# A change to a kernel

A Trainium2 kernel in Tile for eight cores. Each change is traced through the code before it is run; then its result is given, and at the end why.

## The inputs

From the reference program:

~~~python
D_MODEL = 1024
BATCH = 1
SEQ = 512
DEPTH = 1
GRID_W = 64
CTX_LEN = 256
F32 = jnp.float32
NORM_EPS = 1e-6
HG_HEADS = 4
HG_HEAD_DIM = 128
HG_WIDTH = HG_HEADS * HG_HEAD_DIM
HG_CHUNK = 32
HG_EXP_CLIP = 30.0
AT_HEADS = 8
AT_KV_HEADS = 2
AT_HEAD_DIM = 64
AT_GROUP = AT_HEADS // AT_KV_HEADS
AT_Q_BLOCK = 128
ROPE_THETA = 10000.0
HY_WIDTH = 512
HY_EMB_DIM = 33
HY_BANDS = (HY_EMB_DIM - 1) // 2
HY_FILTER_WIDTH = 64
HY_INNER = 2
HY_FAST_DECAY = 0.3
HY_SLOW_DECAY = 1.5
HY_TARGET = 1e-2
D_FF = 2816
SPLIT_SIZES = (HG_WIDTH, HG_WIDTH, HG_WIDTH, HG_WIDTH, HG_WIDTH,
               AT_HEADS * AT_HEAD_DIM, AT_KV_HEADS * AT_HEAD_DIM, AT_KV_HEADS * AT_HEAD_DIM,
               3 * HY_WIDTH, 3 * D_MODEL)
D_IN = sum(SPLIT_SIZES)
SPLIT_POINTS = tuple(sum(SPLIT_SIZES[:i + 1]) for i in range(len(SPLIT_SIZES) - 1))
kernel_name = "hybrid_dit_hgrn2_gqa_hyena_ctxprefix"
~~~

The reference program's inputs, by name, type and shape, before any split over the cores:

~~~text
x: bfloat16 [1, 512, 1024]
c: bfloat16 [1, 1024]
ctx: bfloat16 [1, 256, 1024]
c_ctx: bfloat16 [1024]
w_ada: bfloat16 [1, 1024, 6144]
b_ada: bfloat16 [1, 6144]
g_pre_mix: bfloat16 [1, 1024]
g_post_mix: bfloat16 [1, 1024]
g_pre_ffn: bfloat16 [1, 1024]
g_post_ffn: bfloat16 [1, 1024]
w_in: bfloat16 [1, 1024, 7936]
hg_lower_bounds: bfloat16 [1, 2, 512]
hg_norm: bfloat16 [1, 128]
q_norm: bfloat16 [1, 64]
k_norm: bfloat16 [1, 64]
hy_conv_w: bfloat16 [1, 3, 1536]
hy_conv_b: bfloat16 [1, 1536]
hy_w1: bfloat16 [1, 33, 64]
hy_b1: bfloat16 [1, 64]
hy_wi: bfloat16 [1, 2, 64, 64]
hy_bi: bfloat16 [1, 2, 64]
hy_freq: bfloat16 [1, 64]
hy_w_last: bfloat16 [1, 64, 1024]
hy_bias: bfloat16 [1, 512]
w_oa: bfloat16 [1, 512, 1024]
w_ob: bfloat16 [1, 512, 1024]
w_oc: bfloat16 [1, 512, 1024]
w_out: bfloat16 [1, 1024, 1024]
w_up: bfloat16 [1, 1024, 5632]
ffn_conv_w: bfloat16 [1, 3, 5632]
ffn_conv_b: bfloat16 [1, 5632]
w_down: bfloat16 [1, 2816, 1024]
~~~

## The kernel

This version passes the check below. Parts that the changes do not touch are left out, as marked.

~~~python
import math
import ml_dtypes
import numpy as np
import concourse.bass as bass
from concourse import mybir
F32 = mybir.dt.float32
BF = mybir.dt.bfloat16
U8 = mybir.dt.uint8
AF = mybir.ActivationFunctionType
OP = mybir.AluOpType
GROUPS = [list(range(8))]
EPS = 1e-6
L = 512
ds = bass.ds
def input_shard_spec():
    c8 = ("core_a", "core_b", "hbm")
    return {
        "w_oa": (None, None, c8),
        "w_ob": (None, None, c8),
        "w_oc": (None, None, c8),
        "w_down": (None, c8, None),
    }
def _tables():
# ... lines 24 to 41 left out
    dft = np.stack([np.cos(ang), np.sin(ang)], axis=1)
# ... lines 43 to 45 left out
    col = np.tile(np.arange(64), rows).astype(np.float32)
# ... lines 47 to 89 left out
def kernel(tc, ins, outs, dbg=None):
    nc = tc.nc
    T = {k: nc.inline_tensor(v, name="tab_" + k) for k, v in _tables().items()}
# ... lines 93 to 101 left out
    ):
        def S(name, shape, dt=BF):
            return sb.tile(list(shape), dt, name=name)
        def temps(tag, bufs):
            return lambda name, shape, dt=BF: wk.tile(list(shape), dt, name=name, tag=tag, bufs=bufs)
        VH, VT, VY = temps("th", 4), temps("ta", 5), temps("ty", 4)
        def banks(tag, bufs):
            return lambda shape, dt=F32: psp.tile(list(shape), dt, name=tag, tag=tag, bufs=bufs)
        PA, PS, PC = banks("pa", 2), banks("ps", 2), banks("pc", 2)
        PB = lambda shape, dt=F32: PS([128, 1024], F32)
        def gather(dst, src_, stream, whole=None):
            with tc.collective(
                replica_groups=GROUPS, shared_outs=[dst if whole is None else whole], sems=1, stream=stream
            ) as cc:
                n = cc.remote_dma_broadcast_einops(dst, src_, remote_sem=cc.sems[0], repeat="R p f -> S p R f")
                cc.wait_inc(cc.sems[0], n, acquire=[dst if whole is None else whole])
        def dump(name, ap):
            if dbg is not None:
                dbg(nc, name, ap)
        ident = S("ident", [128, 128])
        VA = S("VA", [16, 128])
        VB = S("VB", [10, 128])
        VB2 = S("VB2", [28, 128])
        vh = S("vh", [128, 28], F32)
        VC = S("VC", [4, 64])
        VC2 = S("VC2", [17, 64])
        VD = S("VD", [8, 384])
# ... lines 129 to 135 left out
        wxv = S("wxv", [128, 8, 128])
# ... lines 137 to 143 left out
        cf = S("cf", [128, 12 + 128], F32)
        wl = S("wl", [64, 2, 64])
        decay = S("decay", [128, 4, 64], F32)
        cb = S("cb", [128, 512 + 1024])
        dft = S("dft", [128, 4, 2, L])
# ... lines 149 to 161 left out
        def load(out_, in_, lag=2):
            d = sp.dma_start(out=out_, in_=in_)
            if len(big) >= lag:
                tc.add_manual_dep(
                    d.ins,
                    big[-lag].ins.name,
                    mybir.DependencyInfo(mybir.DependencyClass.Sync, mybir.DependencyReason.DATA),
                    reason="few loads in flight",
                )
            big.append(d)
# ... lines 172 to 187 left out
        def win(out_, col, n):
            load(out_, w_in[:, :, ds(col, n)])
# ... lines 190 to 208 left out
        sp.dma_start(
            out=wl[:],
            in_=ins["hy_w_last"][0].rearrange("a (g c) -> a g c", g=2)[:, :, ds(pid * 64, 64)],
        )
        sp.dma_start(out=decay[:], in_=T["decay"][:, :, ds(pid * 64, 64)])
        win(w5[:, :, 3, :], hh * 128 + 2048, 128)
        win(wv[:, :, 0:128], hh * 128 + 1536, 128)
# ... lines 216 to 220 left out
        for q in range(2):
            load(dft[:, 2 * q : 2 * q + 2], T["dft"][:, 2 * q : 2 * q + 2, :, :])
        win(wxv[:, :, 0:64], pid * 64 + 3840, 64)
        win(wxv[:, :, 64:128], pid * 64 + 4352, 64)
        for g in range(3):
            win(wg[:, :, g, :], pid * 128 + 4864 + 1024 * g, 128)
# ... lines 227 to 250 left out
        dve.memset(epst[:], EPS)
        PSc = S("PSc", [128, 4, 257], F32)
        pe_ = PSc[:].rearrange("p (a b) c -> p a b c", b=2)
        dve.memset(pe_[:, :, 0, 256:257], 1.0)
        dve.memset(pe_[:, :, 1, 0:1], 1.0)
        zero1 = S("zero1", [128, 1], F32)
        dve.memset(zero1[:], 0.0)
        perm = cb[:, 0:512].rearrange("p (a b) -> p a b", a=4)
        sel = cb[:, 512:1536].rearrange("p (j g b) -> p j g b", j=2, g=4)
        quarter = S("quarter", [128, 4, 128])
        pool.memset(quarter[:], 0.0)
        for g in range(4):
            pool.memset(quarter[:, g, 32 * g : 32 * g + 32], 1.0)
        gate = [None]
        inphase = []
        def order(inst, after):
            tc.add_manual_dep(
                inst.ins,
                after.ins.name,
                mybir.DependencyInfo(mybir.DependencyClass.NoSync, mybir.DependencyReason.DATA),
                reason="table",
            )
        def phase(setname):
            g = act.preload_act_table_set(setname)
            for i_ in inphase:
                order(g, i_)
            inphase.clear()
            inphase.append(g)
            gate[0] = g
        def ACT(*a, **k):
            r = act.activation(*a, **k)
            if gate[0] is not None:
                order(r, gate[0])
            inphase.append(r)
            return r
        def sigmoids(f, k, z):
            n_ = z.shape[-1]
            t_ = wk.tile([128, 2, 256], F32, name="tnh", tag="ty", bufs=4)
            tv_ = t_[:] if len(z.shape) == 3 else t_[:, 0, :]
            ACT(tv_, z, AF.Tanh, scale=0.5)
            dve.tensor_scalar(f, tv_, 0.5, 0.5, OP.mult, OP.add)
            act.activation(k, tv_, AF.Identity, bias=half[:], scale=-0.5)
        def rstd_from(out_ap, in_ap, n):
            ACT(out_ap, in_ap, AF.Ln, bias=epst[0 : out_ap.shape[0], :], scale=1.0 / n)
            ACT(out_ap, out_ap, AF.Exp, scale=-0.5)
        gate[0] = g0
        inphase.append(g0)
        with tc.high_priority():
# ... lines 299 to 301 left out
            dve.tensor_tensor_reduce(
                sq[0:96, 512:1024], xo[:, 512:1024], xo[:, 512:1024], 1.0, 0.0, OP.mult, OP.add, ssq[:, 1:2]
            )
            rs = S("rs", [96, 1], F32)
            nv = S("nv", [96, 1], F32)
            drs = S("drs", [96, 96])
            dve.tensor_tensor(nv[:], ssq[:, 0:1], ssq[:, 1:2], OP.add)
            rstd_from(rs[:], nv[:], 1024)
            phase("silu_and_others")
            drsi = dve.tensor_scalar(drs[:], ident[0:96, 0:96], rs[:], None, OP.mult)
            xt = S("xt", [128, 2, 4, 96])
            xa = x[:].rearrange("p a c -> p (a c)").rearrange("p (g r k t) -> p g r k t", g=2, r=8, k=4)
            for g in range(2):
                b = PA([128, 4, 96])
                for k in range(4):
                    c0 = g * 512 + k * 128
                    pe.matmul(b[:, k, :], xo[:, c0 : c0 + 128], drs[:], start=True, stop=True)
                if g == 0:
                    dve.tensor_copy(xt[:, g], b[:])
                else:
                    act.copy(xt[:, g], b[:])
            def xgather(g):
                gather(xa[:, g].rearrange("p r k t -> p r (k t)"), xt[:, g].rearrange("p k t -> p (k t)"), "x%d" % g, xa[:, g])
            xgather(0)
        with tc.high_priority():
            bk = PA([128, 16], BF)
            pe.transpose(bk[:], VA[:], ident[0:16, 0:16])
            src = S("src", [128, 8, 2])
            ACT(src[:].rearrange("p k s -> p s k"), bk[:].rearrange("p (s k) -> p s k", s=2), AF.Silu)
            bk = PA([128, 10], BF)
            pe.transpose(bk[:], VB[:, :], ident[0:10, 0:10])
            vb = S("vb", [128, 10], F32)
            dve.tensor_copy(vb[:], bk[:])
# ... lines 335 to 341 left out
            modi = dve.tensor_tensor(
                mod[:],
                b[:].rearrange("p (j s) -> p j s", s=2),
                vb[:, 8:10].unsqueeze(2).to_broadcast([128, 2, 2]),
                OP.add,
            )
            mall = S("mall", [128, 16, 2], F32)
            gather(mall[:].rearrange("p (r j) s -> p r (j s)", r=8), mod[:].rearrange("p j s -> p (j s)"), "ada", mall[:])
        modp = S("modp", [128, 4], F32)
        pi = pool.tensor_copy(modp[:], mod[:].rearrange("p j s -> p (j s)"))
        with tc.high_priority(), tc.issue_after(pi.ins):
            xgather(1)
        gs1 = S("gs1", [128, 8, 2], F32)
        with tc.high_priority():
            dve.scalar_tensor_tensor(
                gs1[:], mall[:, 8:16, :], 1.0, vb[:, 0:8].unsqueeze(2).to_broadcast([128, 8, 2]), OP.add, OP.mult
            )
            hx = S("hx", [128, 8, 768])
            for k in range(8):
                xk = xa[:, k // 4, :, k % 4, :]
                lastd = dve.tensor_scalar(
                    hx[:, k, 0:512].rearrange("p (r t) -> p r t", r=8),
                    xk[:, :, 0:64],
                    gs1[:, k, 0:1],
                    mall[:, k, 0:1],
                    OP.mult,
                    OP.add,
                )
                xc_ = hx[:, k, 512:768].rearrange("p (r t) -> p r t", r=8)
                if k % 2:
                    act.activation(xc_, xk[:, :, 64:96], AF.Identity, bias=mall[:, k, 1:2], scale=gs1[:, k, 1:2])
                else:
                    pool.tensor_scalar(xc_, xk[:, :, 64:96], gs1[:, k, 1:2], mall[:, k, 1:2], OP.mult, OP.add)
        dump("hx", hx[:])
        def proj(out_ap, lhs, rhs):
            for k in range(8):
                pe.matmul(out_ap, lhs(k), rhs(k), start=k == 0, stop=k == 7)
        own = lambda k: hx[:, k, ds(th * 256, 256)]
        oth = lambda k: hx[:, k, ds(256 - th * 256, 256)]
        ctxr = lambda k: hx[:, k, 512:768]
        allx = lambda k: hx[:, k, 0:512]
        bk = PC([128, 4], BF)
        order(pe.transpose(bk[0:64, 0:4], VC[:, :], ident[0:4, 0:4]), lastm)
        vc = S("vc", [64, 4], F32)
        order(dve.tensor_copy(vc[:], bk[0:64, 0:4]), modi)
        frs = S("frs", [64, 1], F32)
        dve.tensor_scalar(frs[:], vc[:, 3:4], 1.0 / (2 * math.pi), None, OP.mult)
        order(dve.tensor_copy(hw1[:], hw1b[:]), modi)
        order(dve.tensor_copy(hwi[:], hwib[:]), modi)
        MAGIC = 12582912.0
        hall = S("hall", [64, 8, 64])
        curs = [zT[:]]
        def fstep(j):
            cur = curs[0]
            b = PC([64, 64])
            pe.matmul(b[:], hw1[:] if j == 0 else hwi[:, j - 1, :], cur, start=True, stop=True)
            y = wk.tile([64, 64], F32, name="fy", tag="fy", bufs=2)
            yi = dve.tensor_scalar(y[:], b[:], vc[:, j : j + 1], frs[:], OP.add, OP.mult)
            kf = wk.tile([64, 64], F32, name="fk", tag="fk", bufs=1)
            dve.tensor_scalar(kf[:], y[:], MAGIC, MAGIC, OP.add, OP.subtract)
            dve.tensor_tensor(y[:], y[:], kf[:], OP.subtract)
            h_ = S("fh%d" % j, [64, 64], F32 if j < 2 else BF)
            ACT(h_[:], y[:], AF.Sin, scale=2 * math.pi * (1 - 1e-6))
            curs[0] = h_[:]
            if j == 2:
                gather(hall[:], curs[0], "filt")
        for j in range(3):
            fstep(j)
# ... lines 410 to 412 left out
        def alt(tile_ap, m, lo, hi, slot_stride=256):
            base = tile_ap[:, 0, lo:hi]
            return bass.AP(
                base.tensor, base.offset, [list(base.ap[0]), [2 * m, (hi - lo) // (2 * m)], [slot_stride + m, 2], [1, m]]
            )
        b = PA([128, 2, 256])
        for g in range(2):
            proj(b[:, g, :], lambda k: w5[:, k, 1 + g, :], own)
        sigmoids(Tf[:], Kt[:], b[:])
        b = PC([128, 2, 256])
        for g in range(2):
            proj(b[:, g, :], lambda k: w5[:, k, 1 + g, :], ctxr)
        fc = VH("fc", [128, 2, 256], F32)
        kc = VH("kc", [128, 2, 256], F32)
        sigmoids(fc[:], kc[:], b[:])
        bq = PA([128, 256])
        proj(bq[:], lambda k: w5[:, k, 0, :], own)
        q0 = S("q0", [128, 256])
        dve.tensor_copy(q0[:], bq[:])
        dve.tensor_tensor(Qt[:, 0, :], bq[:], Tf[:, 1, :], OP.mult)
        dve.tensor_tensor(Qt[:, 1, :], bq[:], Tf[:, 0, :], OP.mult)
        K0 = S("K0", [128, 256])
        dve.tensor_tensor(K0[:], Kt[:, 0, :], Kt[:, 1, :], OP.add)
        AT = S("AT", [128, 6, 256])
        atdiag = bass.AP(AT[:].tensor, AT[:].offset, [list(AT[:].ap[0]), [384, 2], [1, 128]])
        b = PA([128, 2, 128])
        for c in range(2):
            pe.matmul(b[:, c, :], K0[:, c * 128 : c * 128 + 128], q0[:, c * 128 : c * 128 + 128], start=True, stop=True)
        dve.tensor_copy(atdiag, b[:])
        Tms = [Tf]
        def level(l):
            Tm = Tms[0]
            m = 1 << l
            nb = 256 // m
            if l < 7:
                b = PA([128, 2, 128])
                for c in range(2):
                    for e in range(2):
                        pe.matmul(
                            b[:, c, :].rearrange("p (a e m) -> p a e m", e=2, m=m)[:, :, e, :],
                            Kt[:, 1 - e, c * 128 : c * 128 + 128],
                            Qt[:, e, c * 128 : c * 128 + 128].rearrange("p (a e m) -> p a e m", e=2, m=m)[:, :, e, :],
                            start=True,
                            stop=True,
                        )
            else:
                b = PA([128, 2, 128])
                pe.matmul(b[:, 0, :], Kt[:, 0, 0:128], Qt[:, 1, 128:256], start=True, stop=True)
                pe.matmul(b[:, 1, :], Kt[:, 1, 128:256], Qt[:, 0, 0:128], start=True, stop=True)
            kv = alt(Kt[:], m, 0, 256)
            qv = alt(Qt[:], m, 0, 256)
            t0 = Tm[:, 0, 0:1]
            pstep = list(t0.ap[0])
            kt_in = bass.AP(t0.tensor, t0.offset + 1, [pstep, [2, nb // 2], [nb - 1, 2], [0, m]])
            qt_in = bass.AP(t0.tensor, t0.offset + nb + 1, [pstep, [2, nb // 2], [-nb - 1, 2], [0, m]])
            dve.tensor_tensor(qv, qv, qt_in, OP.mult)
            if l < 7:
                pool.tensor_tensor(kv, kv, kt_in, OP.mult)
                dve.copy_predicated(
                    atdiag, mask[:, l, :].unsqueeze(1).to_broadcast([128, 2, 128]), b[:]
                )
                Tn = S("T%d" % (l + 1), [128, 2, nb // 2], F32)
                tv = Tm[:].rearrange("p s (a e) -> p s a e", e=2)
                dve.tensor_tensor(Tn[:], tv[:, :, :, 0], tv[:, :, :, 1], OP.mult)
                Tms[0] = Tn
            else:
                act.copy(AT[:, 0, 128:256], b[:, 0, :])
                act.copy(AT[:, 1, 0:128], b[:, 1, :])
        level(0)
        b = PC([128, 256])
        proj(b[:], lambda k: w5[:, k, ds(2 - th, 1), :].rearrange("p a c -> p (a c)"), oth)
        fo = VH("fo", [128, 256], F32)
        ko = VH("ko", [128, 256], F32)
# ... lines 486 to 502 left out
        for i, n in enumerate((128, 128, 96)):
            load(wdn[0:n, i, :], ins["w_down"][0, i * 128 : i * 128 + n, :])
        t1 = PS([128, 2, 512])
        t2 = PS([128, 2, 512])
        bqa, bkx = t1[:, 0, 0:256], t1[:, 1, :]
        bkc = t2[0:64, 0, 0:256]
        bk = PC([128, 20], BF)
        bt = PC([128, 5])
        for hf_ in range(2):
            hp = slice(hf_ * 64, hf_ * 64 + 64)
            pe.transpose(bk[hp, 0:15], VC2[0:15, :], ident[0:15, 0:15])
            pe.matmul(bt[hp, 0:4], VC2[:, :], ident[0:17, 1 + hf_ : 11 + hf_ : 3], start=True, stop=True)
            pe.matmul(bt[hp, 4:5], VC2[:, :], ident[0:17, 15 + hf_ : 16 + hf_], start=True, stop=True)
        v2 = S("v2", [128, 15], F32)
        wx0 = S("wx0", [128, 5], F32)
        act.copy(v2[:], bk[:, 0:15])
        act.copy(wx0[:], bt[:])
        hyd, qn, kn = (v2[:, i : i + 1] for i in (12, 13, 14))
# ... lines 521 to 550 left out
        for s in range(2):
            dve.tensor_tensor(kzr[:, s, :], kz[:, 0:512], ropek[:, s, :], OP.mult)
        level(3)
        vall = S("vall", [128, 6, 192])
        def vt(i2):
            b = PC([128, 2, 192])
            for i in range(2):
                t0 = (i2 * 2 + i) * 128
                for k in range(8):
                    pe.matmul(b[:, i, :], hx[:, k, t0 : t0 + 128], wv[:, k, :], start=k == 0, stop=k == 7)
            act.copy(vall[:, 2 * i2 : 2 * i2 + 2, :], b[:])
        vt(0)
        level(4)
        bsq = t2[:, 1, 0:256]
        pe.matmul(bsq, bones[:], sqq[:], start=True, stop=True)
        t3 = PS([128, 1024])
        pe.matmul(t3[:, 0:512], ones[0:64, :], sqk[:, 0:512], start=True, stop=True)
        pe.matmul(t3[:, 512:768], ones[0:64, :], sqk[:, 512:768], start=True, stop=True)
        rq = VT("rq", [128, 256], F32)
        rk = S("rk", [128, 768], F32)
        rstd_from(rq[:], bsq, 64)
        rstd_from(rk[:], t3[:, 0:768], 64)
        vt(1)
        level(5)
        t4 = PS([128, 2, 512])
        for s in range(2):
            pe.matmul(t4[:, 0, 0:256], perm[:, s, :], qzr[:, s, :], start=s == 0, stop=s == 1)
        qrT = S("qrT", [128, 256])
        dve.tensor_tensor(qrT[:], t4[:, 0, 0:256], rq[:], OP.mult)
        krT = S("krT", [128, 768])
        t5 = PS([128, 1024])
        for s in range(2):
            pe.matmul(t5[:, 0:512], perm[0:64, 2 + s, :], kzr[:, s, :], start=s == 0, stop=s == 1)
        pe.matmul(t5[:, 512:768], perm[0:64, 2, :], kz[:, 512:768], start=True, stop=True)
        dve.tensor_tensor(krT[:], t5[:, 0:768], rk[:], OP.mult)
        vt(2)
        vtok = vall[:, :, 0:128]
        zb = zero1[:].to_broadcast([128, 256])
        def scan_suffix(slot, f):
            dve.tensor_tensor_scan(PSc[:, slot, 0:256][:, ::-1], f[:, ::-1], zb, 1.0, OP.mult, OP.add)
        def scan_prefix(slot, f):
            dve.tensor_tensor_scan(PSc[:, slot, 1:257], f, zb, 1.0, OP.mult, OP.add)
        scan_suffix(0, fc[:, 0, :])
        scan_prefix(1, fc[:, 1, :])
        scan_suffix(2, fo[:])
        scan_prefix(3, fo[:])
        Kc = S("Kc", [128, 2, 256])
        Ko = S("Ko", [128, 2, 256])
        pool.tensor_tensor(Kc[:, 0, :], kc[:, 0, :], PSc[:, 0, 1:257], OP.mult)
        pool.tensor_tensor(Kc[:, 1, :], kc[:, 1, :], PSc[:, 1, 0:256], OP.mult)
        pool.tensor_tensor(Ko[:, 0, :], ko[:], PSc[:, 2, 1:257], OP.mult)
        pool.tensor_tensor(Ko[:, 1, :], ko[:], PSc[:, 3, 0:256], OP.mult)
        cq = S("cq", [128, 2], F32)
        dve.scalar_tensor_tensor(
            cq[:], tht[:, ::-1], PSc[:, 2, 0:1], tht[:], OP.mult, OP.add
        )
        level(6)
        b = PC([128, 4, 128])
        for i in range(4):
            pe.matmul(b[:, i, :], hall[:, 2 * i : 2 * i + 2, :].rearrange("a r t -> a (r t)"), wl[:].rearrange("a g c -> a (g c)"), start=True, stop=True)
        hf = VY("hf", [128, 4, 2, 64], F32)
        for g in range(2):
            dve.tensor_tensor(hf[:, :, g, :], b[:, :, g * 64 : g * 64 + 64], decay[:], OP.mult)
        hsd = S("hsd", [128, 4, 2, 64])
        dve.tensor_tensor(hsd[:, :, 0, :], hf[:, :, 0, :], hf[:, :, 1, :], OP.add)
        dve.tensor_tensor(hsd[:, :, 1, :], hf[:, :, 0, :], hf[:, :, 1, :], OP.subtract)
        kr_ = S("kfr", [128, 4, 64], F32)
        ki_ = S("kfi", [128, 2, 4, 64], F32)
        level(7)
        mneg = S("mneg", [128, 4], F32)
        psm = S("psm", [128, 4], F32)
        PT = S("PT", [128, 4, 6, 128])
        pbf = [VT("pbf", [128, 768]) for t in range(4)]
        bm = S("bm", [128, 256])
        stiles = {}
        def score(t):
            i, j = t // 2, t % 2
            hp = slice(64 * j, 64 * j + 64)
            st = PS([128, 1024])
            lhs = qrT[hp, i * 128 : i * 128 + 128]
            pe.matmul(st[:, 0:512], lhs, krT[hp, 0:512], start=True, stop=True)
            pe.matmul(st[:, 512:768], lhs, krT[hp, 512:768], start=True, stop=True)
            stiles[t] = st
        def soft(t):
            st = stiles[t]
            dve.reduce_max(mneg[:, t : t + 1], st[:, 0:768], axis=mybir.AxisListType.X, negate=True)
            ACT(pbf[t][:], st[:, 0:768], AF.Exp, bias=mneg[:, t : t + 1], accum_out=psm[:, t : t + 1])
            dve.reciprocal(psm[:, t : t + 1], psm[:, t : t + 1])
        def ptr(t):
            i, j = t // 2, t % 2
            b = PA([128, 6, 128], BF)
            for c in range(6):
                pe.transpose(b[:, c, :], pbf[t][:, c * 128 : c * 128 + 128], ident[:])
            if t % 2:
                act.copy(PT[:, t], b[:])
            else:
                dve.tensor_copy(PT[:, t], b[:])
        pvs = {}
        def pv(t):
            b = PA([128, 64])
            for c in range(6):
                pe.matmul(b[:], PT[:, t, c, :], vall[:, c, 128:192], start=c == 0, stop=c == 5)
            ob = wk.tile([128, 64], BF, name="ob", tag="ob", bufs=4)
            dve.tensor_scalar(ob[:], b[:], psm[:, t : t + 1], None, OP.mult)
            pvs[t] = ob
        gz = S("gz", [128, 3, 512])
        gt = gz
        def gate_z(g):
            b = PC([128, 512])
            proj(b[:], lambda k: wg[:, k, g, :], allx)
            act.copy(gz[:, g, :], b[:])
        dgx = S("dgx", [128, 3, 128])
        dg0 = S("dg0", [128, 3, 64])
        for t_ in range(3):
            dve.tensor_scalar(dgx[:, t_, :], ident[:], wx0[:, t_ : t_ + 1], None, OP.mult)
            dve.tensor_scalar(dg0[h2_, t_, :], ident[h2_, 64:128], v2[h2_, 3 * t_ : 3 * t_ + 1], None, OP.mult)
        zx = S("zx", [128, 514])
        dve.memset(zx[:, 0:514:513], 0.0)
        score(0)
        score(1)
        Qc = S("Qc", [128, 2, 256])
        for s in range(2):
            dve.tensor_scalar(Qc[:, s, :], Qt[:, s, :], cq[:, s : s + 1], None, OP.mult)
        b = PA([128, 2, 256])
        for c in range(2):
            pe.matmul(
                b[:, c, :],
                Ko[:, ds(1 - th, 1), c * 128 : c * 128 + 128].rearrange("p a c -> p (a c)"),
                Qt[:, ds(th, 1), :].rearrange("p a c -> p (a c)"),
                start=True,
                stop=True,
            )
        act.copy(AT[:, 2:4, :], b[:])
        b = PA([128, 2, 256])
        for c in range(2):
            pe.matmul(b[:, c, :], Kc[:, 0, c * 128 : c * 128 + 128], Qc[:, 1, :], start=True, stop=False)
            pe.matmul(b[:, c, :], Kc[:, 1, c * 128 : c * 128 + 128], Qc[:, 0, :], start=False, stop=True)
        dve.tensor_copy(AT[:, 4:6, :], b[:])
        dump("AT", AT[:])
        bxv = PC([128, 512])
        proj(bxv[:], lambda k: wxv[:, k, :], allx)
        act.copy(zx[:, 1:513], bxv[:])
        soft(0)
        def kd(ft):
            b = PC([128, 2, 128])
            for cs in range(2):
                for i in range(4):
                    pe.matmul(
                        b[:, cs, :],
                        dft[:, i, cs, ft * 128 : ft * 128 + 128],
                        hsd[:, i, :, :].rearrange("p g c -> p (g c)"),
                        start=i == 0,
                        stop=i == 3,
                    )
            t1 = wk.tile([128, 2, 64], F32, name="kt", tag="kt", bufs=2)
            act.activation(t1[:, 0, :], b[:, 1, 0:64], AF.Copy, scale=cf[:, 4 + ft : 5 + ft])
            act.activation(t1[:, 1, :], b[:, 1, 64:128], AF.Copy, scale=cf[:, 8 + ft : 9 + ft])
            dve.scalar_tensor_tensor(
                kr_[:, ft, :], b[:, 0, 0:64], cf[:, ft : ft + 1], t1[:, 0, :], OP.mult, OP.add
            )
            dve.scalar_tensor_tensor(
                ki_[:, 0, ft, :], b[:, 0, 64:128], cf[:, 4 + ft : 5 + ft], t1[:, 1, :], OP.mult, OP.add
            )
        bo = PA([128, 256])
        for n_, c in enumerate((0, 1, 2, 3, 4, 5)):
            if c < 2:
                lhs = vtok[:, ds(th * 2 + c, 1), :].rearrange("p a c -> p (a c)")
            elif c < 4:
                lhs = vtok[:, ds(2 - th * 2 + (c - 2), 1), :].rearrange("p a c -> p (a c)")
            else:
                lhs = vtok[:, c, :]
            pe.matmul(bo[:], lhs, AT[:, c, :], start=n_ == 0, stop=n_ == 5)
        sqo = VH("sqo", [128, 256])
        act.activation(sqo[:], bo[:], AF.Square)
        b = PA([128, 256])
        pe.matmul(b[:], ones[:], sqo[:], start=True, stop=True)
        rso = VH("rso", [128, 256], F32)
        rstd_from(rso[:], b[:], 128)
        og = VH("og", [128, 256], F32)
        dve.scalar_tensor_tensor(og[:], bo[:], wx0[:, 4:5], zs[:], OP.mult, OP.mult)
        am = S("am", [128, 256])
        dve.tensor_tensor(am[:], og[:], rso[:], OP.mult)
        dump("am", am[:])
        c_all = S("c_all", [128, 8, 256])
        a_all = ada1
        b_all = S("b_all", [128, 8, 256])
        gather(a_all[:], am[:], "a")
        kd(0)
        soft(1)
        b = PC([128, 512])
        for t_ in range(3):
            pe.matmul(b[:], dgx[:, t_, :], zx[:, t_ : t_ + 512], start=t_ == 0, stop=t_ == 2)
        cvx = VY("cvx", [64, 512], F32)
        act.activation(cvx[:], b[0:64, :], AF.Identity, bias=wx0[0:64, 3:4])
        u = S("u", [64, 512])
        dve.scalar_tensor_tensor(u[:], b[64:128, :], wx0[64:128, 3:4], cvx[:], OP.add, OP.mult)
        ptr(0)
        pv(0)
        score(2)
        kd(1)
        b = PC([128, 4, 64], BF)
        for i in range(4):
            pe.transpose(b[:, i, :], u[:, i * 128 : i * 128 + 128], ident[0:64, 0:64])
        uT = S("uT", [128, 4, 64])
        act.copy(uT[:], b[:])
        ptr(1)
        pv(1)
        score(3)
        soft(2)
        b = PC([64, 512])
        for t_ in range(3):
            pe.matmul(b[:], dg0[h2_, t_, :], z0[h2_, t_ : t_ + 512], start=t_ == 0, stop=t_ == 2)
        cv0 = S("cv0", [64, 512], F32)
        act.activation(cv0[:], b[:], AF.Identity, bias=v2[0:64, 9:10])
        kd(2)
        kd(3)
        dve.tensor_scalar(ki_[:, 1], ki_[:, 0], -1.0, None, OP.mult)
        bU = PC([128, 2, 4, 64])
        for ft in range(4):
            for cs in range(2):
                for i in range(4):
                    pe.matmul(
                        bU[:, cs, ft, :],
                        dft[:, i, cs, ft * 128 : ft * 128 + 128],
                        uT[:, i, :],
                        start=i == 0,
                        stop=i == 3,
                    )
        y1 = VY("y1", [128, 2, 4, 64], F32)
        y2 = VY("y2", [128, 2, 4, 64], F32)
        dve.tensor_tensor(y1[:], bU[:], kr_[:].unsqueeze(1).to_broadcast([128, 2, 4, 64]), OP.mult)
        dve.tensor_tensor(y2[:, 0], bU[:, 1], ki_[:, 0], OP.mult)
        dve.tensor_tensor(y2[:, 1], bU[:, 0], ki_[:, 1], OP.mult)
        Y = S("Y", [128, 2, 4, 64])
        dve.tensor_tensor(Y[:], y1[:], y2[:], OP.add)
        soft(3)
        ptr(2)
        pv(2)
        gate_z(0)
        ptr(3)
        pv(3)
        b = PA([128, 256], BF)
        for t in range(4):
            j, i = t % 2, t // 2
            pe.transpose(b[64 * j : 64 * j + 64, i * 128 : i * 128 + 128], pvs[t][:], ident[:])
        act.copy(bm[:], b[:])
        dump("bm", bm[:])
        gather(b_all[:], bm[:], "b")
        by = PC([64, 512])
        for cs in range(2):
            for ft in range(4):
                pe.matmul(by[:], Y[:, cs, ft, :], dft[:, ft, cs, :], start=cs == 0 and ft == 0, stop=cs == 1 and ft == 3)
        ct = VY("ct", [128, 256], F32)
        cm = S("cm", [128, 256])
        for h in range(2):
            hp, ht = slice(64 * h, 64 * h + 64), slice(256 * h, 256 * h + 256)
            dve.scalar_tensor_tensor(ct[hp, :], u[:, ht], hyd[0:64, :], by[:, ht], OP.mult, OP.add)
            dve.tensor_tensor(cm[hp, :], ct[hp, :], cv0[:, ht], OP.mult)
        dump("cm", cm[:])
        gather(c_all[:], cm[:], "c")
        gate_z(1)
        gate_z(2)
        bk = PC([128, 28], BF)
        pe.transpose(bk[:], VB2[:], ident[0:28, 0:28])
        dve.tensor_copy(vh[:], bk[:])
        b = PC([128, 4])
        for j in range(4):
            for k in range(8):
                pe.matmul(
                    b[:, j : j + 1], ada2[:, k, j * 128 : j * 128 + 128], src[:, k, 0:1], start=k == 0, stop=k == 7
                )
        mod2 = S("mod2", [128, 4], F32)
        dve.tensor_tensor(mod2[:], b[:], vh[:, 0:4], OP.add)
        mall2 = S("mall2", [128, 32], F32)
        gather(mall2[:].rearrange("p (r j) -> p r j", r=8), mod2[:], "ada2", mall2[:])
        b = PC([128, 24], BF)
        for i, n_ in enumerate((128, 128, 96)):
            pe.transpose(b[0:n_, i * 8 : i * 8 + 8], VD[:, i * 128 : i * 128 + n_], ident[0:8, 0:8])
        vd = S("vd", [128, 24], F32)
        dve.tensor_copy(vd[:, 0:16], b[:, 0:16])
        dve.tensor_copy(vd[0:96, 16:24], b[0:96, 16:24])
        vdr = vd[:].rearrange("p (i r a) -> p i r a", i=3, r=4)
        b = PC([128, 8, 64], BF)
        for k in range(8):
            pe.transpose(b[:, k, :], xc[:, k * 128 : k * 128 + 128], ident[0:64, 0:64])
        xT = S("xT", [128, 8, 64])
        act.copy(xT[:], b[:])
        gm8 = S("gm8", [128, 8], F32)
        gs8 = S("gs8", [128, 8], F32)
        g5 = S("g5", [128, 8], F32)
        dve.tensor_tensor(gm8[:], mall2[:, 0:8], vh[:, 4:12], OP.mult)
        dve.scalar_tensor_tensor(gs8[:], mall2[:, 16:24], 1.0, vh[:, 12:20], OP.add, OP.mult)
        dve.tensor_tensor(g5[:], mall2[:, 24:32], vh[:, 20:28], OP.mult)
        sh8 = mall2[:, 8:16]
        wvf = wv[:].rearrange("p k c -> p (k c)").rearrange("p (z k t) -> p z k t", z=3, k=8)
        GS, SH, x1 = wvf[:, 0], wvf[:, 1], wvf[:, 2]
        pool.tensor_copy(GS, gs8[:].unsqueeze(2).to_broadcast([128, 8, 64]))
        pool.tensor_copy(SH, sh8.unsqueeze(2).to_broadcast([128, 8, 64]))
        b = PC([128, 256])
        for j in range(2):
            for g in range(4):
                dg = wk.tile([128, 128], BF, name="dg", tag="dg", bufs=2)
                dve.tensor_scalar(dg[:], ident[:], g5[:, 2 * g + j : 2 * g + j + 1], None, OP.mult)
                pe.matmul(b[:, j * 128 : j * 128 + 128], quarter[:, g, :], dg[:], start=g == 0, stop=g == 3)
        G5 = S("G5", [128, 256], F32)
        act.copy(G5[:], b[:])
        phase("sigmoid_and_others")
        for g in range(3):
            ACT(gt[:, g, :], gz[:, g, :], AF.Sigmoid)
        phase("natural_log_exp_and_others")
        ba = PA([128, 512])
        for k in range(4):
            pe.matmul(ba[:], woa[:, k, :], a_all[:, 2 * k : 2 * k + 2, :].rearrange("p a t -> p (a t)"), start=k == 0, stop=k == 3)
        bb = PA([128, 512])
        for k in range(4):
            pe.matmul(bb[:], wob[:, k, :], b_all[:, 2 * k : 2 * k + 2, :].rearrange("p a t -> p (a t)"), start=k == 0, stop=k == 3)
        bct = PS([128, 2, 512])
        bc = [bct[:, h, 0:256] for h in range(2)]
        for k in range(8):
            for h in range(2):
                hp = slice(64 * h, 64 * h + 64)
                pe.matmul(bc[h], woc[hp, k, :], c_all[hp, k, :], start=k == 0, stop=k == 7)
        m1 = VY("m1", [128, 512])
        m2 = VY("m2", [128, 512])
        m3 = VY("m3", [128, 512])
        mT = S("mT", [128, 512])
        dve.tensor_tensor(m1[:], ba[:], gt[:, 0, :], OP.mult)
        dve.tensor_tensor(m2[:], bb[:], gt[:, 1, :], OP.mult)
        dve.tensor_tensor(m1[:], m1[:], m2[:], OP.add)
        for h in range(2):
            ht = slice(256 * h, 256 * h + 256)
            dve.tensor_tensor(m3[:, ht], bc[h], gt[:, 2, ht], OP.mult)
        dve.tensor_tensor(
            mT[:].rearrange("p (s h t) -> p h s t", s=8, h=2),
            m1[:].rearrange("p (h s t) -> p h s t", s=8, h=2),
            m3[:].rearrange("p (h s t) -> p h s t", s=8, h=2),
            OP.add,
        )
        dump("mT", mT[:])
# ... lines 890 to 901 left out
        def over_ch(ap):
            return ap.unsqueeze(2).to_broadcast([128, 8, 64])
        def over_blk(ap):
            return ap.unsqueeze(1).to_broadcast([128, 8, 64])
        def tok_rstd(name, src_ap):
            sq = VH(name + "q", [128, 8, 64])
            act.activation(sq[:], src_ap, AF.Square)
            b = PC([128, 64])
            for blk in range(8):
                pe.matmul(b[:], ones[:], sq[:, blk, :], start=blk == 0, stop=blk == 7)
            r = S(name, [128, 64], F32)
            rb = S(name + "b", [128, 64])
            ACT(r[:], b[:], AF.Ln, bias=epst[:], scale=1.0 / 1024)
            ACT(rb[:], r[:], AF.Exp, scale=-0.5)
            return rb
# ... lines 917 to 957 left out
        NI = (128, 128, 96)
# ... lines 959 to 1062 left out
~~~

## The check

Each version is built for the chip and then run in the instruction-level simulator with its race detector on. The run must end, and the outputs must be finite and agree with the reference within bounds. A version can fail by a data race, a semaphore race, a deadlock, NaN or inf, wrong values, a read of memory that it has not written, or a refusal by the build. The simulator fills memory that was never written with NaN and refuses most reads of bytes that still belong to an earlier tile. Tile gives a tile its slot at its first write; tiles of one tag take their slots in the order in which the code first writes them, while other ready work may be reordered; a deadlock over slots is found when the kernel is built. The race detector takes semaphore waits and drains, with what follows from them, as order. Queue order serves between TensorE's matmuls and transposes, except in the row-tile case below; on another engine it does not order a compute instruction's write after an earlier compute instruction's read, whatever the distance. It also counts as data races, when nothing orders them, two engines on one PSUM bank and 32-partition quadrant, reads included; two matmuls from different row tiles of one tiling mode into one bank and quadrant; and two Pool instructions in which different Q7 cores both read or both write the same 16 partitions, the cores being counted from each operand's start partition. A wait on an engine's compute instruction covers its earlier compute instructions. Most reads of SBUF or PSUM bytes last written under another tensor's name are refused, padding included.

## Change 1, to the kernel above

~~~diff
--- before.py
+++ after.py
@@ -257,10 +257,6 @@
         dve.memset(zero1[:], 0.0)
         perm = cb[:, 0:512].rearrange("p (a b) -> p a b", a=4)
         sel = cb[:, 512:1536].rearrange("p (j g b) -> p j g b", j=2, g=4)
-        quarter = S("quarter", [128, 4, 128])
-        pool.memset(quarter[:], 0.0)
-        for g in range(4):
-            pool.memset(quarter[:, g, 32 * g : 32 * g + 32], 1.0)
         gate = [None]
         inphase = []
         def order(inst, after):
@@ -353,11 +349,13 @@
             xgather(1)
         gs1 = S("gs1", [128, 8, 2], F32)
         with tc.high_priority():
-            dve.scalar_tensor_tensor(
+            gsi = dve.scalar_tensor_tensor(
                 gs1[:], mall[:, 8:16, :], 1.0, vb[:, 0:8].unsqueeze(2).to_broadcast([128, 8, 2]), OP.add, OP.mult
             )
             hx = S("hx", [128, 8, 768])
             for k in range(8):
+                if k == 4:
+                    mid = lastd
                 xk = xa[:, k // 4, :, k % 4, :]
                 lastd = dve.tensor_scalar(
                     hx[:, k, 0:512].rearrange("p (r t) -> p r t", r=8),
@@ -397,6 +395,8 @@
             pe.matmul(b[:], hw1[:] if j == 0 else hwi[:, j - 1, :], cur, start=True, stop=True)
             y = wk.tile([64, 64], F32, name="fy", tag="fy", bufs=2)
             yi = dve.tensor_scalar(y[:], b[:], vc[:, j : j + 1], frs[:], OP.add, OP.mult)
+            if j > 0:
+                order(yi, (gsi, mid)[j - 1])
             kf = wk.tile([64, 64], F32, name="fk", tag="fk", bufs=1)
             dve.tensor_scalar(kf[:], y[:], MAGIC, MAGIC, OP.add, OP.subtract)
             dve.tensor_tensor(y[:], y[:], kf[:], OP.subtract)
@@ -440,6 +440,7 @@
             pe.matmul(b[:, c, :], K0[:, c * 128 : c * 128 + 128], q0[:, c * 128 : c * 128 + 128], start=True, stop=True)
         dve.tensor_copy(atdiag, b[:])
         Tms = [Tf]
+        lvq = [None]
         def level(l):
             Tm = Tms[0]
             m = 1 << l
@@ -465,7 +466,7 @@
             pstep = list(t0.ap[0])
             kt_in = bass.AP(t0.tensor, t0.offset + 1, [pstep, [2, nb // 2], [nb - 1, 2], [0, m]])
             qt_in = bass.AP(t0.tensor, t0.offset + nb + 1, [pstep, [2, nb // 2], [-nb - 1, 2], [0, m]])
-            dve.tensor_tensor(qv, qv, qt_in, OP.mult)
+            lvq[0] = dve.tensor_tensor(qv, qv, qt_in, OP.mult)
             if l < 7:
                 pool.tensor_tensor(kv, kv, kt_in, OP.mult)
                 dve.copy_predicated(
@@ -583,11 +584,23 @@
             pe.matmul(t5[:, 0:512], perm[0:64, 2 + s, :], kzr[:, s, :], start=s == 0, stop=s == 1)
         pe.matmul(t5[:, 512:768], perm[0:64, 2, :], kz[:, 512:768], start=True, stop=True)
         dve.tensor_tensor(krT[:], t5[:, 0:768], rk[:], OP.mult)
+        b = PC([128, 4, 128])
+        for i in range(4):
+            pe.matmul(b[:, i, :], hall[:, 2 * i : 2 * i + 2, :].rearrange("a r t -> a (r t)"), wl[:].rearrange("a g c -> a (g c)"), start=True, stop=True)
+        hf = VY("hf", [128, 4, 2, 64], F32)
+        for g in range(2):
+            dve.tensor_tensor(hf[:, :, g, :], b[:, :, g * 64 : g * 64 + 64], decay[:], OP.mult)
+        hsd = S("hsd", [128, 4, 2, 64])
+        dve.tensor_tensor(hsd[:, :, 0, :], hf[:, :, 0, :], hf[:, :, 1, :], OP.add)
+        dve.tensor_tensor(hsd[:, :, 1, :], hf[:, :, 0, :], hf[:, :, 1, :], OP.subtract)
+        kr_ = S("kfr", [128, 4, 64], F32)
+        ki_ = S("kfi", [128, 2, 4, 64], F32)
         vt(2)
         vtok = vall[:, :, 0:128]
+        level(6)
         zb = zero1[:].to_broadcast([128, 256])
         def scan_suffix(slot, f):
-            dve.tensor_tensor_scan(PSc[:, slot, 0:256][:, ::-1], f[:, ::-1], zb, 1.0, OP.mult, OP.add)
+            order(dve.tensor_tensor_scan(PSc[:, slot, 0:256][:, ::-1], f[:, ::-1], zb, 1.0, OP.mult, OP.add), lvq[0])
         def scan_prefix(slot, f):
             dve.tensor_tensor_scan(PSc[:, slot, 1:257], f, zb, 1.0, OP.mult, OP.add)
         scan_suffix(0, fc[:, 0, :])
@@ -604,18 +617,26 @@
         dve.scalar_tensor_tensor(
             cq[:], tht[:, ::-1], PSc[:, 2, 0:1], tht[:], OP.mult, OP.add
         )
-        level(6)
-        b = PC([128, 4, 128])
-        for i in range(4):
-            pe.matmul(b[:, i, :], hall[:, 2 * i : 2 * i + 2, :].rearrange("a r t -> a (r t)"), wl[:].rearrange("a g c -> a (g c)"), start=True, stop=True)
-        hf = VY("hf", [128, 4, 2, 64], F32)
-        for g in range(2):
-            dve.tensor_tensor(hf[:, :, g, :], b[:, :, g * 64 : g * 64 + 64], decay[:], OP.mult)
-        hsd = S("hsd", [128, 4, 2, 64])
-        dve.tensor_tensor(hsd[:, :, 0, :], hf[:, :, 0, :], hf[:, :, 1, :], OP.add)
-        dve.tensor_tensor(hsd[:, :, 1, :], hf[:, :, 0, :], hf[:, :, 1, :], OP.subtract)
-        kr_ = S("kfr", [128, 4, 64], F32)
-        ki_ = S("kfi", [128, 2, 4, 64], F32)
+        def kd(ft):
+            b = PC([128, 2, 128])
+            for cs in range(2):
+                for i in range(4):
+                    pe.matmul(
+                        b[:, cs, :],
+                        dft[:, i, cs, ft * 128 : ft * 128 + 128],
+                        hsd[:, i, :, :].rearrange("p g c -> p (g c)"),
+                        start=i == 0,
+                        stop=i == 3,
+                    )
+            t1 = wk.tile([128, 2, 64], F32, name="kt", tag="kt", bufs=2)
+            act.activation(t1[:, 0, :], b[:, 1, 0:64], AF.Copy, scale=cf[:, 4 + ft : 5 + ft])
+            act.activation(t1[:, 1, :], b[:, 1, 64:128], AF.Copy, scale=cf[:, 8 + ft : 9 + ft])
+            dve.scalar_tensor_tensor(
+                kr_[:, ft, :], b[:, 0, 0:64], cf[:, ft : ft + 1], t1[:, 0, :], OP.mult, OP.add
+            )
+            dve.scalar_tensor_tensor(
+                ki_[:, 0, ft, :], b[:, 0, 64:128], cf[:, 4 + ft : 5 + ft], t1[:, 1, :], OP.mult, OP.add
+            )
         level(7)
         mneg = S("mneg", [128, 4], F32)
         psm = S("psm", [128, 4], F32)
@@ -668,6 +689,9 @@
         dve.memset(zx[:, 0:514:513], 0.0)
         score(0)
         score(1)
+        bxv = PC([128, 512])
+        proj(bxv[:], lambda k: wxv[:, k, :], allx)
+        act.copy(zx[:, 1:513], bxv[:])
         Qc = S("Qc", [128, 2, 256])
         for s in range(2):
             dve.tensor_scalar(Qc[:, s, :], Qt[:, s, :], cq[:, s : s + 1], None, OP.mult)
@@ -687,30 +711,24 @@
             pe.matmul(b[:, c, :], Kc[:, 1, c * 128 : c * 128 + 128], Qc[:, 0, :], start=False, stop=True)
         dve.tensor_copy(AT[:, 4:6, :], b[:])
         dump("AT", AT[:])
-        bxv = PC([128, 512])
-        proj(bxv[:], lambda k: wxv[:, k, :], allx)
-        act.copy(zx[:, 1:513], bxv[:])
         soft(0)
-        def kd(ft):
-            b = PC([128, 2, 128])
-            for cs in range(2):
-                for i in range(4):
-                    pe.matmul(
-                        b[:, cs, :],
-                        dft[:, i, cs, ft * 128 : ft * 128 + 128],
-                        hsd[:, i, :, :].rearrange("p g c -> p (g c)"),
-                        start=i == 0,
-                        stop=i == 3,
-                    )
-            t1 = wk.tile([128, 2, 64], F32, name="kt", tag="kt", bufs=2)
-            act.activation(t1[:, 0, :], b[:, 1, 0:64], AF.Copy, scale=cf[:, 4 + ft : 5 + ft])
-            act.activation(t1[:, 1, :], b[:, 1, 64:128], AF.Copy, scale=cf[:, 8 + ft : 9 + ft])
-            dve.scalar_tensor_tensor(
-                kr_[:, ft, :], b[:, 0, 0:64], cf[:, ft : ft + 1], t1[:, 0, :], OP.mult, OP.add
-            )
-            dve.scalar_tensor_tensor(
-                ki_[:, 0, ft, :], b[:, 0, 64:128], cf[:, 4 + ft : 5 + ft], t1[:, 1, :], OP.mult, OP.add
-            )
+        b = PC([128, 512])
+        for t_ in range(3):
+            pe.matmul(b[:], dgx[:, t_, :], zx[:, t_ : t_ + 512], start=t_ == 0, stop=t_ == 2)
+        cvx = VY("cvx", [64, 512], F32)
+        act.activation(cvx[:], b[0:64, :], AF.Identity, bias=wx0[0:64, 3:4])
+        u = S("u", [64, 512])
+        dve.scalar_tensor_tensor(u[:], b[64:128, :], wx0[64:128, 3:4], cvx[:], OP.add, OP.mult)
+        soft(1)
+        kd(0)
+        ptr(0)
+        pv(0)
+        score(2)
+        b = PC([128, 4, 64], BF)
+        for i in range(4):
+            pe.transpose(b[:, i, :], u[:, i * 128 : i * 128 + 128], ident[0:64, 0:64])
+        uT = S("uT", [128, 4, 64])
+        act.copy(uT[:], b[:])
         bo = PA([128, 256])
         for n_, c in enumerate((0, 1, 2, 3, 4, 5)):
             if c < 2:
@@ -735,36 +753,19 @@
         a_all = ada1
         b_all = S("b_all", [128, 8, 256])
         gather(a_all[:], am[:], "a")
-        kd(0)
-        soft(1)
-        b = PC([128, 512])
-        for t_ in range(3):
-            pe.matmul(b[:], dgx[:, t_, :], zx[:, t_ : t_ + 512], start=t_ == 0, stop=t_ == 2)
-        cvx = VY("cvx", [64, 512], F32)
-        act.activation(cvx[:], b[0:64, :], AF.Identity, bias=wx0[0:64, 3:4])
-        u = S("u", [64, 512])
-        dve.scalar_tensor_tensor(u[:], b[64:128, :], wx0[64:128, 3:4], cvx[:], OP.add, OP.mult)
-        ptr(0)
-        pv(0)
-        score(2)
         kd(1)
-        b = PC([128, 4, 64], BF)
-        for i in range(4):
-            pe.transpose(b[:, i, :], u[:, i * 128 : i * 128 + 128], ident[0:64, 0:64])
-        uT = S("uT", [128, 4, 64])
-        act.copy(uT[:], b[:])
         ptr(1)
         pv(1)
         score(3)
         soft(2)
+        kd(2)
+        kd(3)
+        dve.tensor_scalar(ki_[:, 1], ki_[:, 0], -1.0, None, OP.mult)
         b = PC([64, 512])
         for t_ in range(3):
             pe.matmul(b[:], dg0[h2_, t_, :], z0[h2_, t_ : t_ + 512], start=t_ == 0, stop=t_ == 2)
         cv0 = S("cv0", [64, 512], F32)
         act.activation(cv0[:], b[:], AF.Identity, bias=v2[0:64, 9:10])
-        kd(2)
-        kd(3)
-        dve.tensor_scalar(ki_[:, 1], ki_[:, 0], -1.0, None, OP.mult)
         bU = PC([128, 2, 4, 64])
         for ft in range(4):
             for cs in range(2):
@@ -786,7 +787,6 @@
         soft(3)
         ptr(2)
         pv(2)
-        gate_z(0)
         ptr(3)
         pv(3)
         b = PA([128, 256], BF)
@@ -808,8 +808,6 @@
             dve.tensor_tensor(cm[hp, :], ct[hp, :], cv0[:, ht], OP.mult)
         dump("cm", cm[:])
         gather(c_all[:], cm[:], "c")
-        gate_z(1)
-        gate_z(2)
         bk = PC([128, 28], BF)
         pe.transpose(bk[:], VB2[:], ident[0:28, 0:28])
         dve.tensor_copy(vh[:], bk[:])
@@ -848,12 +846,17 @@
         pool.tensor_copy(SH, sh8.unsqueeze(2).to_broadcast([128, 8, 64]))
         b = PC([128, 256])
         for j in range(2):
-            for g in range(4):
-                dg = wk.tile([128, 128], BF, name="dg", tag="dg", bufs=2)
-                dve.tensor_scalar(dg[:], ident[:], g5[:, 2 * g + j : 2 * g + j + 1], None, OP.mult)
-                pe.matmul(b[:, j * 128 : j * 128 + 128], quarter[:, g, :], dg[:], start=g == 0, stop=g == 3)
+            dg = wk.tile([128, 4, 32], BF, name="dg", tag="dg", bufs=2)
+            g5j = g5[:].rearrange("p (g j) -> p g j", j=2)[:, :, j]
+            dve.tensor_copy(dg[:], g5j.unsqueeze(2).to_broadcast([128, 4, 32]))
+            pe.matmul(
+                b[:, j * 128 : j * 128 + 128], dg[:].rearrange("p g t -> p (g t)"), ident[:], start=True, stop=True
+            )
         G5 = S("G5", [128, 256], F32)
         act.copy(G5[:], b[:])
+        gate_z(0)
+        gate_z(1)
+        gate_z(2)
         phase("sigmoid_and_others")
         for g in range(3):
             ACT(gt[:, g, :], gz[:, g, :], AF.Sigmoid)
~~~

### Trace

1. Hunks in order.
 - `quarter` and its Pool memsets are removed (1024 bytes per partition).
 - `gsi` and `mid` capture two Vector instructions.
 - `yi` gains a NoSync edge for j = 1 and j = 2.
 - `lvq[0]` holds the Qt multiply of each level.
 - The `hf`/`hsd` block (tags `pc` and `ty`) moves ahead of `vt(2)`. `level(6)` (tag `pa`) moves ahead of the scans. Each suffix scan is ordered after `lvq[0]`.
 - The definition of `kd` moves up, and `bxv` (`pc`) moves ahead of `Qc`.
 - The convolution, `u`, `soft(1)`, `kd(0)`, `ptr(0)`, `pv(0)`, `score(2)` and `uT` move ahead of `bo` (`pa`).
 - `kd(2)`, `kd(3)` and the negation move ahead of the `cv0` block.
 - `gate_z(0..2)` (`pc`) moves behind `G5`. `dg` becomes [128, 4, 32] and the G5 matmuls are rewritten.

2. The G5 algebra comes first, since values change there. Before, `quarter[p, g, m]` is 1 for m in 32g..32g+31 and every p, while `dg[p, c] = ident[p, c] * g5[p, 2g+j]`. Summed over g and p, out[m, c] = g5[c, 2(m//32)+j]. After, `g5j` is `g5` viewed as p, g, j at fixed j, so g5j[p, g] = g5[p, 2g+j], and dg[p, g, t] = g5[p, 2g+j]. The matmul computes lhsT.T @ rhs = sum over p of dg[p, m] * ident[p, c] = dg[c, m] = g5[c, 2(m//32)+j]. At j = 1, m = 127, both give g5[c, 7]. Rounding to bf16 is applied once in each form. The values are the same.

3. Legality of those operands. `dg` is 4*32*2 = 256 bytes, the same as 128*2. The copy reads fp32 SBUF with steps 2 and 0 and writes bf16 SBUF from partition 0. Both matmul operands are bf16 with K = 128, and the output is 128 fp32 columns. Does `start=True` at j = 1 damage j = 0? The Trainium skill's PSUM page says `first_mm` clears status bits over the bank, never data. The j = 0 group is finished after its single matmul, so columns 0..127 stay. The two `dg` tiles use two slots.

4. Is `quarter` still read anywhere? Its only printed reader is the removed matmul line. Lines 890 to 1062 are partly left out, so a reader there cannot be excluded or assumed. No reader is printed, and the removed memsets produced nothing else.

5. The new edges in `fstep`. `mid = lastd` runs at k == 4, so it names the k = 3 Vector instruction, which reads `xa` group 0 only. For j = 1 the target is index 0, `gsi`; for j = 2 it is index 1, `mid`. j = 0 is skipped. Can this make a cycle? `gsi` needs `mall` and `vb`; `mid` needs `gs1`, `mall` and `x0`'s gather. None of them needs `hall`, `y` or a PC tile of `fstep`. Both targets are traced before `fstep` is called, so every edge points backwards. While `yi` waits it holds one PC slot, and the hx loop claims no PSUM.

6. Could a NoSync edge hide a true dependency? `yi` reads `b`, `vc`, `frs` and writes `y`; `gsi` writes `gs1` and `mid` writes `hx`. The suffix scan reads `fc` or `fo` and writes `PSc`; `lvq[0]` is `dve.tensor_tensor(qv, qv, qt_in, OP.mult)`, touching Qt and T6. No bytes are shared in any pair, so nothing needed a semaphore there.

7. `level(6)` before the scans. Trip l = 6: m = 64, nb = 4, Tm = T6, shape [128, 2, 4]. It writes Kt, Qt, AT and T7 [128, 2, 2]. Scans, the Pool products and the `cq` instruction read fc, fo, kc, ko, PSc, zero1 and tht and write PSc, Kc, Ko and cq, so they are disjoint from the level. `lvq[0]` is None only before `level(0)`; by the first scan it holds level 6's instruction. `level(7)` follows and reads T7, Kt and Qt as before. `Qc` reads Qt after level 7 in both orders.

8. The moved `hf` block reads `hall`, `wl` and `decay`, all written earlier in code: `hall` by the "filt" gather at j = 2. In tag `pc` the order is now vt(1), the hf bank, vt(2). If the gather is late, vt(2) may have to follow. Does the gather need vt(2) on any core? `hall` depends on fstep 2, then on `mid`, both earlier. The wait ends. The bank holds 4*128*4 = 2048 bytes, one bank. `hf` is read by the two `hsd` operations and is then free in tag `ty`.

9. PC onward: bxv, convolution, kd(0), u transpose, kd(1), kd(2), kd(3), cv0, bU, by. Each tile has a reader immediately after it that uses no later PC tile. `bxv` is released by `act.copy(zx[:, 1:513], bxv[:])`, and the convolution reads `zx` after that copy and the memset of columns 0 and 513. `u` is written before its transposes, now with `soft(1)`, `kd(0)`, `ptr(0)`, `pv(0)` and `score(2)` between. `uT` is read only by bU. kd(0) finds `hsd`, `kr_` and `ki_` defined above it. `cvx` takes a `ty` slot after `hf` and frees it at `u`.

10. PA is the tighter tag, since `bo` lives through the norm. Order: the two AT banks, ptr(0), pv(0), bo, the norm bank, ptr(1), pv(1). bo takes ptr(0)'s slot after `dve.tensor_copy(PT[:, t], b[:])`. The norm bank takes pv(0)'s after `ob` is written. ptr(1) needs a slot that bo or the norm bank frees: bo's last reader is `og`, which needs `bo`, `wx0` and `zs`, nothing from ptr(1), and the norm bank is released by the Ln in `rstd_from`. pv(1) reads PT after ptr(1)'s copy, so ptr(1)'s slot is free by then. No loop closes. `soft(1)` precedes ptr(1), so pbf[1] exists.

11. PS: score(0) and score(1) fill both slots. score(2) takes slot 0 after `soft(0)`'s max and Exp; score(3) takes slot 1 after `soft(1)`. Scores with j = 0 and j = 1 are on row tiles 0 and 64, but alternate tiles hold them: t = 0, 2 in one slot and t = 1, 3 in the other. Each slot is re-used only once its readers finish, and those readers waited on the old matmuls. The four `ob` tiles have four slots.

12. `ki_[:, 1]` is negated from `ki_[:, 0]`. In the new order kd(0) to kd(3) all precede the negation, so all four ft slices are written, and y2 reads afterwards. The cv0 block reads dg0, z0 and v2 only.

13. `gate_z` late. It reads `hx` through `allx` and `wg`, and writes `gz`. Is either overwritten between the old and new place? The printed re-use there is `wv` (GS and SH) and `ada1` as `a_all`; neither is `hx` or `wg`. The sigmoids read gz[:, g, :] for g = 0, 1, 2, all written just above. The plain `act.copy` falls near the sigmoid table load; the ScalarE page puts copy in every table set, so its value holds even if it is issued after the load. PC: G5's bank waits on the ada2 gather, whose source `mod2` precedes all of this, so gate_z can be late but never stuck.

14. Collective order stays x0, ada, x1, filt, a, b, c, ada2, and no gather now needs something produced only by a later one. Space shrinks by `quarter`'s 1024 bytes and grows by nothing printed.

15. Weighing: no fault was followed to a failure. The riskiest new access is the delayed `gate_z` read of `hx` and `wg`, closed by the printed writers in between, which touch neither; next is `bo` in tag `pa`, closed by `og` needing no later PA tile. The remainder of risk lies in a possible unseen use of `quarter` and in the builder's slot scheduling. The forecast is a pass.

Verdict before the run: it passes the check (chance of passing: 87 in 100).

### Result

The version passed the check.

## Why change 1 passed

A near version read memory that it had not written, or went out of bounds:

~~~text
concourse.bass_interp.WorkerFailure: Worker process crashed during simulation: 1 (exit code 1), 2 (exit code 1), 4 (exit code 1), 6 (exit code 1), 7 (exit code 1), 8 (exit code 1)
Worker 1 raised RuntimeError: Attempt to read data for sbuf tensor kfr_645 (id: 111) accessed memory that's partially uninitialized
(The other workers' errors are in this exception's `raised`, and on stderr.)
~~~

From that version to this one:

~~~diff
--- before.py
+++ after.py
@@ -760,4 +760,6 @@
         soft(2)
         kd(2)
+        kd(3)
+        dve.tensor_scalar(ki_[:, 1], ki_[:, 0], -1.0, None, OP.mult)
         b = PC([64, 512])
         for t_ in range(3):
@@ -784,6 +786,4 @@
         dve.tensor_tensor(Y[:], y1[:], y2[:], OP.add)
         soft(3)
-        kd(3)
-        dve.tensor_scalar(ki_[:, 1], ki_[:, 0], -1.0, None, OP.mult)
         ptr(2)
         pv(2)
~~~

The change moves `kd(2)`, `kd(3)` and `dve.tensor_scalar(ki_[:, 1], ki_[:, 0], -1.0, None, OP.mult)`, and it could break most easily there. Each `kd(ft)` writes one slice, `kr_[:, ft, :]` and `ki_[:, 0, ft, :]`. `dve.tensor_tensor(y1[:], bU[:], kr_[:]...)` then reads all four `kr_` slices, and the `y2` products read both halves of `ki_`. In this version `kd(3)` and the negation stand after `kd(2)`, before `bU`, `y1` and `y2`, so every slice has a writer earlier in the code.

The near version differs only in placing those two lines after `Y` and `soft(3)`. There `kr_[:, 3, :]`, 64 of 256 columns, has no writer before `y1`. The run refused it: "sbuf tensor kfr_645 ... partially uninitialized". `kfr` is the name given to `kr_`. The message names no instruction; the reader is likely `y1`, its first full reader in the code. The later `y2` reads of `ki_` would lack a writer too; not run separately.

The deciding rule comes from the code and the message. Tile derives dependencies from accesses in traced order, so a writer traced after a reader becomes something that waits for the read and supplies nothing to it.

On a chip. No chip run of this version is shown, and a pass in the simulator leaves that open.

The trace in hindsight. Step 12 decided it: kd(0) to kd(3) write "all four ft slices" before the negation and the readers. It names only y2 as reader, though y1 reads `kr_` first.

Step 13 is false at "The printed re-use there is `wv` (GS and SH) and `ada1` as `a_all`": `gather(a_all[:], am[:], "a")` comes before the old `gate_z(0)`, outside the interval. Its conclusion stands, since neither buffer is `hx` or `wg`.

Step 15 ranked the `gate_z` read as riskiest; the near run points to the `kd` results instead. Steps 4, 13 and 14 rest partly on left-out lines. For this check, the pass settles the doubts about an unseen reader of `quarter` and about slot scheduling.

To carry over. When calls that each fill one slice are moved in a Tile kernel, list every slice and confirm that each writer, and any operation derived from it, stands before the first whole-tile read in code order.
